# A change to a kernel

A Trainium2 kernel in raw Bass. Each change is traced through the code before it is run; then its result is given, and at the end why.

## The inputs

From the reference program:

~~~python
D_MODEL = 1024
BATCH = 1
SEQ = 256
DEPTH = 2
GRID_W = 64
N_HEADS = 16
N_KV_HEADS = 4
HEAD_DIM = D_MODEL // N_HEADS
GROUP = N_HEADS // N_KV_HEADS
Q_BLOCK = 128
ROPE_THETA = 10000.0
ATTN_QKV = N_HEADS * HEAD_DIM + 2 * N_KV_HEADS * HEAD_DIM
GLA_HEADS = 4
GLA_DK = D_MODEL // 2 // GLA_HEADS
GLA_DV = D_MODEL // GLA_HEADS
GLA_QK = GLA_HEADS * GLA_DK
GLA_V = GLA_HEADS * GLA_DV
GATE_RANK = 16
GATE_TAU = 16.0
GLA_CHUNK = 64
GLA_IN = 2 * GLA_QK + 2 * GLA_V + 2 * GATE_RANK
D_FF = 4 * D_MODEL
N_MIXERS = 2
N_ATTN = (DEPTH + 1) // 2
N_GLA = DEPTH // 2
EPS = 1e-6
N_ATTN_HEADS = 8
ATTN_HEAD_DIM = 64
ATTN_WIDTH = N_ATTN_HEADS * ATTN_HEAD_DIM
MOBA_BLOCK = 256
MOBA_TOPK = 3
Q_CHUNK = 16
CONV_WIDTH = 512
CONV_K = 3
N_BRANCH = 2
SPLIT_SIZES = (ATTN_WIDTH, ATTN_WIDTH, ATTN_WIDTH, CONV_WIDTH, CONV_WIDTH, CONV_WIDTH, D_MODEL, D_MODEL)
IN_COLS = sum(SPLIT_SIZES)
SPLIT_POINTS = tuple(int(s) for s in np.cumsum(SPLIT_SIZES)[:-1])
PEER_HEADS = 8
def setup_inputs(seed=0):
    out = dict(first_inputs(seed))
    for name, value in second_inputs(seed + 1).items():
        if name != "x":
            out[name + "_2"] = value
    return out
def setup_inputs(seed=0):
    import zlib
    import numpy as np
    out = dict(_drawn_inputs(seed))
    spreads = {}
    factors = {'attn_q_norm': 3.731, 'attn_k_norm': 3.43, 'norm2_g_2': 2.878, 'final_g_2': 2.91}
    for name, (base, spread) in spreads.items():
        noise = np.random.default_rng([zlib.crc32(name.encode()), seed]).standard_normal(out[name].shape)
        drawn = base * np.exp(spread * noise) if base else spread * noise
        out[name] = __import__('jax').numpy.asarray(drawn.astype(out[name].dtype))
    for name, factor in factors.items():
        out[name] = (out[name] * factor).astype(out[name].dtype)
    return out
~~~

## The kernel

This version passes the check below. Parts that the changes do not touch are left out, as marked.

~~~python
import math
from contextlib import ExitStack, contextmanager
import numpy as np
import concourse.bass as bass
from concourse import mybir
ALU = mybir.AluOpType
ACT = mybir.ActivationFunctionType
AX = mybir.AxisListType
F32 = mybir.dt.float32
F32R = mybir.dt.float32r
U32 = mybir.dt.uint32
P = 128
D = 1024
S = 256
T = S // P
KC = D // P
HALF = 512
# ... lines 18 to 27 left out
LAYERS = 2
# ... lines 29 to 31 left out
PH, NKEYS, DKEY, TOPK = 8, 128, 128, 16
# ... lines 33 to 37 left out
SHIFT1, SCALE1, GATE1, SHIFT2, SCALE2, GATE2 = range(6)
class Chain:
    def __init__(self, eng, sem):
        self.eng, self.sem, self.n = eng, sem, 0
# ... lines 42 to 47 left out
        for ins in many:
# ... lines 49 to 52 left out
        for ins in many:
# ... lines 54 to 65 left out
class Stage:
    def __init__(self, nc, K, mem, name):
        K.stages += 1
        self.nc, self.K, self.mem, self.name, self.used = nc, K, mem, f"{name}{K.stages}", 0
    def sb(self, name, shape, dt=F32):
        return self.mem.enter_context(self.nc.sbuf_tensor(f"{self.name}_{name}", shape, dt))
# ... lines 72 to 76 left out
    def pool_sem(self, name):
        self.K.pool_sems += 1
        return self.mem.enter_context(self.nc.semaphore(f"{self.name}_{name}",
# ... lines 80 to 85 left out
        st = Stage(nc, K, mem, name)
# ... lines 87 to 90 left out
def ring_view(K, slot, k=KC):
    return K.ring[:, slot, :].rearrange("p (k n) -> p k n", k=k)
def begin_ring(nc, K):
    K.loaded = K.used = 0
    nc.all_engine_barrier(sems_to_clear=range(K.ring_in[0].num, K.ada_out.num + 1))
def start_panels(dma, K, panels, split_done=None, first=None):
    for src, k in panels:
        before = K.loaded - SLOTS
# ... lines 99 to 105 left out
    first = K.used
# ... lines 107 to 122 left out
        loaded, made, gpsimd_own = map(st.sem, ("loaded", "made", "gpsimd_own"))
# ... lines 124 to 139 left out
def row_of(K, layer, n):
    return K.ada_dram[layer, n:n + 1, :].partition_broadcast(P)
def halves(a, n):
    t, h = n // 2, n % 2
    return a[:, 4 * h:4 * h + 4, t * P:(t + 1) * P]
def norm(nc, K, gain=None, hT=None, out=None, panels=(), there=None):
    with stage(nc, K, "norm") as st:
        xn = st.sb("xn", [P, T, D])
        plain = gain is not None or there is not None
        rows = st.sb("rows", [P, D]) if gain is not None else there if there is not None else K.mod[:, 0, :]
        ssq, ms, std, rstd = (st.sb(n, [P, T]) for n in ("ssq", "ms", "std", "rstd"))
        tp = st.ps("tp", [P, 2 * T, HALF])
        squares = tp[:].rearrange("p (t b) n -> p t (b n)", t=T)
        squared, ms_done, std_done, scaled, xn_done, turned, hi_done, loaded, stored, dve_own = map(
            st.sem, ("squared", "ms_done", "std_done", "scaled", "xn_done", "turned", "hi_done", "loaded",
                     "stored", "dve_own"))
# ... lines 156 to 214 left out
        xn = st.sb("xn", [P, T, D])
        ssq, ms, std, rstd = (st.sb(n, [P, 2, T]) for n in ("ssq", "ms", "std", "rstd"))
        tp = st.ps("tp", [P, 2 * T, HALF])
        squares = tp[:].rearrange("p (t b) n -> p t (b n)", t=T)
        (squared, ms_done, std_done, x_done, scaled, xn_done, turned, hi_done, dve_own) = map(
            st.sem, ("squared", "ms_done", "std_done", "x_done", "scaled", "xn_done", "turned", "hi_done", "dve_own"))
# ... lines 221 to 289 left out
def mlp(nc, K, hT, w_in, w_out, conditions, following=(), rows=(), scale=None):
    PAIRS = D_FF // HALF
# ... lines 292 to 294 left out
    panels = take_panels(K, 2 * PAIRS)
# ... lines 296 to 298 left out
    K.loaded = panels[0] + 2 * PAIRS
    layer, c, rows_ada, bias = conditions
    ROWS = ADA // P
# ... lines 302 to 310 left out
        ada_rows = st.sb("ada_rows", [P, 2, STEPS, D])
# ... lines 312 to 479 left out
        self.K, self.sums, self.bank, self.xn, self.squares, self.rows, self.hT = K, sums, bank, xn, squares, rows, hT
        self.ssq = st.sb("tail_ssq", [P, T, 2])
        self.ms, self.std, self.rstd = (st.sb(f"tail_{n}", [P, T]) for n in ("ms", "std", "rstd"))
# ... lines 483 to 506 left out
    def transposes(self, pe, t):
        for h in range(2):
            pe.wait_ge(self.xn_done, 2 * t + h + 1)
            for k in range(4):
                f = (4 * h + k) * P
                mm = pe.transpose(self.bank(2 * t + h)[:, k * P:(k + 1) * P], self.xn[:, t, f:f + P], self.K.ident[:])
            mm.then_inc(self.turned, 1)
# ... lines 514 to 574 left out
def gla(nc, K, A, memory, csum, gain, own_panels, out_panels, following):
# ... lines 576 to 580 left out
    hT, shared, keysT = memory.hT, memory.shared, memory.keysT
    panels = take_panels(K, PANELS + 2)
    z0 = 2 * GLA_H * GLA_DK + 2 * GLA_H * GLA_DV
    steps = [(r, t) for r in range(2) for t in range(T)]
    order = ((0, 1, 2), (3, 2, 1))
    with stage(nc, K, "gla") as st:
# ... lines 587 to 590 left out
        which = st.sb("which", [P, 2])
        decay = st.sb("decay", [P, 2, GLA_H, N_CHUNKS])
        out_gain = st.sb("out_gain", [P, GLA_DV])
        ssq, ms, std, rstd = (st.sb(n, [P, GLA_H, T]) for n in ("ssq", "ms", "std", "rstd"))
# ... lines 595 to 599 left out
        with ExitStack() as early:
            def first(name, shape):
                return early.enter_context(nc.sbuf_tensor(f"{st.name}_{name}", shape, F32))
# ... lines 603 to 608 left out
        def flat(a):
            return a[:].rearrange("p a n -> p (a n)")
# ... lines 611 to 722 left out
                def transposes(m, n):
                    u = (n, 4 + n)[m == 0]
                    if m == 1:
                        pe.wait_ge(ke_done, n + 1)
                        pe.wait_ge(exped, 13 if n >= 2 else 10)
                    else:
                        pe.wait_ge(qe_done, n + 1)
                        pe.wait_ge(moved, n + 1)
                    for h in range(GLA_H):
                        mm = pe.transpose(turn(n)[:, h * P:(h + 1) * P], grown(n)[m][:, h * P:(h + 1) * P], K.ident[:])
                    mm.then_inc(turned, 1)
# ... lines 734 to 994 left out
                def normalise(half):
                    for t in range(T):
                        for h in (2 * half, 2 * half + 1):
                            ins = dve.scalar_tensor_tensor(out=o[:, t, h, :], in0=o[:, t, h, :],
                                                           scalar=rstd[:, h, t:t + 1],
                                                           in1=gate[:, t, h * GLA_DV:(h + 1) * GLA_DV], op0=ALU.mult,
                                                           op1=ALU.mult)
                        ins.then_inc(ready, 1)
# ... lines 1003 to 1042 left out
    PAIRS = N_HEADS // 2
    GROUPS = ((0, 8), (1, N_KV), (0, 8))
    hT, shared, keysT = memory.hT, memory.shared, memory.keysT
    panels = take_panels(K, PANELS + 2)
    scale = HD ** -0.5
# ... lines 1048 to 1059 left out
        ms, std, rstd = (st.sb(n, [P, 3, T, 8]) for n in ("ms", "std", "rstd"))
# ... lines 1061 to 1063 left out
        def flat(a):
            return a[:].rearrange("p a n -> p (a n)")
# ... lines 1066 to 1073 left out
        (scored, shift_done, exp_done, normed, turned, moved, pv_done, o_hi, o_moved, dve_own) = map(
            st.sem, ("scored", "shift_done", "exp_done", "normed", "turned", "moved", "pv_done", "o_hi", "o_moved",
                     "dve_own"))
# ... lines 1077 to 1144 left out
                def transposes(pair):
                    pe.wait_ge(normed, pair + 1)
                    if pair == 0:
                        pe.wait_ge(moved_in, 2 * T)
                    else:
                        pe.wait_ge(moved, pair)
                    for h in (2 * pair, 2 * pair + 1):
                        for t in range(T):
                            for k in range(T):
                                mm = pe.transpose(turn(h)[:, k, t * P:(t + 1) * P],
                                                  probs[:, h % 4, t, k * P:(k + 1) * P], K.ident[:])
                    mm.then_inc(turned, 1)
# ... lines 1157 to 1361 left out
                def normalise(pair):
                    dve.wait_ge(exp_done, 4 * (pair + 1))
                    c = slice(4 * pair, 4 * pair + 4)
                    own(dve.reciprocal(inverse[:, c], total[:, c]))
                    a = probs[:, slots_of(pair), :, :].rearrange("p h t n -> p (h t) n")
                    dve.tensor_tensor(a, a, inverse[:, c].unsqueeze(2).to_broadcast([P, 4, S]),
                                      ALU.mult).then_inc(normed, 1)
# ... lines 1369 to 1398 left out
def block_one(nc, K, A, memory):
# ... lines 1400 to 1415 left out
    norm(nc, K, gain(0, 0), hT=hT, panels=wide(w_qkv, (0, 2)))
    attention(nc, K, A, memory, gain(1, 0), own_panels=wide(w_qkv, (1,)),
              out_panels=wide(w_o, range(2)), following=pairs(0, range(2)))
    mlp(nc, K, hT, A.mlp_w_in[0], A.mlp_w_out[0], conditions(0), following=wide(w_gla, (1, 0, 2, 3)),
        rows=[(memory.shared[:, 0, :], gain(0, 1).partition_broadcast(P))])
    norm(nc, K, hT=hT, there=memory.shared[:, 0, :])
    with nc.sbuf_tensor("csum0", [P, ADA], F32) as csum:
        gla(nc, K, A, memory, csum, gain(1, 1), own_panels=wide(w_gla, (4, 5)),
            out_panels=wide(A.gla_w_o[0], range(2)), following=pairs(1, range(2)))
    mlp(nc, K, hT, A.mlp_w_in[1], A.mlp_w_out[1], conditions(1), following=wide(A.w_in_2[0], range(SLOTS)),
        rows=[(memory.shared[:, 0, :], A.final_norm.rearrange("(a n) -> a n", a=1).partition_broadcast(P)),
              (memory.shared[:, 1, :], row_of(K, 0, SCALE1)),
              (K.mod[:, 0, :], A.norm1_g_2[0:1, :].partition_broadcast(P)),
              (K.mod[:, 1, :], row_of(K, 0, SHIFT1))],
        scale=memory.shared[:, 1, :])
# ... lines 1431 to 1433 left out
        self.K = K
# ... lines 1435 to 1438 left out
        own = Chain(pool, self.own_sem)
# ... lines 1440 to 1448 left out
def mix(nc, K, A, l, hT, shared, keysT, own_panels, following):
    kinds = ["q", "k", "v", "b", "c", "h", 0, 1, 2, 3]
    PANELS = len(kinds)
    panels = take_panels(K, PANELS + 2)
    FIRST, EVERY = 9, 3
    BUFFERS = 4
    scale = HD ** -0.5
    sub_keys = A.keys_turned[l]
    with stage(nc, K, "mix") as st:
        turned = {n: st.sb(n, [P, 4, S]) for n in ("q", "k", "b", "c", "h")}
# ... lines 1459 to 1473 left out
        turn, o = rest[:, 0, 0:3 * P], rest[:, 1, 0:S]
# ... lines 1475 to 1481 left out
            st.sem, ("scored", "bias_done", "shift_done", "exp_done", "normed", "turned_probs", "moved", "pv_done",
                     "o_hi", "o_moved", "merged", "gated", "back", "dve_own"))
# ... lines 1484 to 1490 left out
        with nc.Block(no_gpsimd_drain=True) as block:
# ... lines 1492 to 1500 stand in the diff
                start_panels(sp, K, own_panels, split_done, panels[0])
                start_panels(sp, K, following, split_done, panels[0])
# ... lines 1503 to 1530 left out
                def transposes(h):
                    pe.wait_ge(normed, h + 1)
                    if h >= 1:
                        pe.wait_ge(moved, h)
                    for b in range(3):
                        mm = pe.transpose(turn[:, b * P:(b + 1) * P], probs[:, h % 2, b * P:(b + 1) * P], K.ident[:])
                    mm.then_inc(turned_probs, 1)
                def weigh(h):
                    pe.wait_ge(moved, h + 1)
                    if h == 0:
                        pe.wait_ge(bank_free, 2 * 3)
                    if h >= 2 and h % 2 == 0:
                        pe.wait_ge(o_moved, h // 2)
                    r = h % 2 * HD
                    pe.matmul(o[r:r + HD, :], v[:, 0, h * HD:(h + 1) * HD], probsT[:, h % 2, 0:S],
                              start=True, stop=False, skip_group_check=True)
                    pe.matmul(o[r:r + HD, P:S], v[:, 1, h * HD:(h + 1) * HD], probsT[:, h % 2, S:3 * P],
                              start=False, stop=True, skip_group_check=True).then_inc(pv_done, 1)
# ... lines 1549 to 1596 left out
                def turn_back(t):
                    for b in range(2):
                        pe.wait_ge(gated, 2 * t + b + 1)
                        for k in range(4):
                            f = (4 * b + k) * P
                            mm = pe.transpose(sums[:, t, b, k * P:(k + 1) * P], gates[:, 0, t, f:f + P], K.ident[:])
                        mm.then_inc(back, 1)
# ... lines 1604 to 1690 left out
                def normalise(h):
                    dve.wait_ge(exp_done, T * (h + 1))
                    c = slice(T * h, T * h + T)
                    own(dve.reciprocal(inverse[:, c], total[:, c]))
                    for t in range(T):
                        a, by = probs[:, h % 2, seen[t]], inverse[:, T * h + t:T * h + t + 1]
                        ins = dve.tensor_scalar(a, a, by, None, ALU.mult)
                    ins.then_inc(normed, 1)
# ... lines 1699 to 1727 left out
def experts(nc, K, A, l, shared, keysT, following=()):
    PAIRS = 13
    GROUP = 4
    UNITS = T * PH
    LAST = UNITS - 1
    ALL = UNITS * TOPK
    rows = A.experts_uv.rearrange("l e a d -> (l e) (a d)")
# ... lines 1735 to 1749 stand in the diff
        xn = st.sb("xn", [P, T, D])
        h2T = st.sb("h2T", [P, KC, S])
        scores = st.sb("scores", [P, T, PH, 2 * NKEYS])
        v_slot = st.sb("v_slot", [P, 8, D])
# ... lines 1754 to 1762 left out
        hot = st.sb("hot", [P, 4 * TOPK, TOPK])
# ... lines 1764 to 1766 left out
        best, e, dots, weight = (st.sb(n, [P, UNITS, TOPK]) for n in ("best", "e", "dots", "weight"))
        shift, total, inverse = (st.sb(n, [P, UNITS]) for n in ("shift", "total", "inverse"))
# ... lines 1769 to 1777 stand in the diff
        fourth = st.ps("fourth", [P, 2, HALF])
        made = (first, second)
        turn = (third, second)
        h2_ps = [a[:].rearrange("p b n -> p (b n)") for a in turn]
        def apart(s):
            return first if s < EARLY and s % 2 else fourth
        def ahead(s):
            return max(s - 2 if s <= EARLY else s - 1, -1) + 1
# ... lines 1786 to 1812 stand in the diff
            return slots[:i].count(slots[i])
# ... lines 1814 to 1823 left out
        with nc.Block() as block:
            @block.sync
# ... lines 1826 to 1832 stand in the diff
                sp.wait_ge(res_done, 3)
                sp.dma_start(there[:, 6:KC, :], source[:, 6:KC, :]).then_inc(K.ring_in[panels[2] % SLOTS], 16)
# ... lines 1835 to 1848 stand in the diff
            @block.gpsimd
            def _(pool):
                def gather(i):
                    n, j = divmod(i, TOPK)
                    pool.indirect_dma_start(
                        pair(i), None, rows,
                        bass.IndirectOffsetOnAxis(ap=at[:, n, j:j + 1], axis=0)).then_inc(pair_in[slot_of(i)], 16)
# ... lines 1856 to 1871 stand in the diff
                    if j == 0:
                        pool.wait_ge(at_ready, n + 1)
                    if i == JOIN[0]:
# ... lines 1875 to 1881 stand in the diff
                    if slot_of(i) in slots[0:i]:
                        pool.wait_ge(v_used, before(i) + 1)
                    gather(i)
            @block.vector
            def _(dve):
                own = Chain(dve, dve_own)
# ... lines 1888 to 1915 stand in the diff
                    own.several(dve.tensor_scalar(half[:, 0, 0, ks], best_at[:, 0, ks], bits, None,
# ... lines 1917 to 1974 left out
                def choose_beside(n, j, many=2):
# ... lines 1976 to 2025 left out
                    else:
                        dve.tensor_scalar(at[:, n:n + many, :], expert_f[:, 0:many], float(l * EXPERTS), None,
                                          ALU.add).then_inc(at_ready, many)
                def unit(n):
                    if n % PH == 0:
                        dve.wait_ge(h2_there, n // PH + 1)
                    for j in range(TOPK):
                        i = n * TOPK + j
# ... lines 2034 to 2049 stand in the diff
                            weigh(i // GROUP)
                weighed = [0]
                def weigh(g):
                    n, k = divmod(g, TOPK // GROUP)
                    some = slice(k * GROUP, (k + 1) * GROUP)
                    if k == 0:
                        dve.wait_ge(e_done, n + 1)
                        own(dve.reciprocal(inverse[:, n:n + 1], total[:, n:n + 1]))
                        own(dve.tensor_scalar(e[:, n, :], e[:, n, :], inverse[:, n:n + 1], None, ALU.mult))
                    dve.wait_ge(gelu_done, g + 1)
                    dve.tensor_tensor(weight[:, n, some], dots[:, n, some], e[:, n, some],
                                      ALU.mult).then_inc(weight_done, 1)
                    weighed[0] = g + 1
# ... lines 2063 to 2093 stand in the diff
                also = scores[:, 0, 4:PH, :].rearrange("p h n -> p (h n)")
                dve.wait_ge(weight_done, ALL // GROUP)
                for n, i in enumerate(BY_DVE):
                    by = weight[:, LAST, i % TOPK:i % TOPK + 1]
                    if n == 0:
                        dve.tensor_scalar(also, v_row(i), by, None, ALU.mult).then_inc(v_by_dve, 1)
# ... lines 2100 to 2108 left out
            def _(act):
                own = Chain(act, act_own)
                def square(t, n):
                    act.wait_ge(x_done, 2 * t + n + 1)
                    own(act.activation(made[t][:, n, :], K.x[:, t, n * HALF:(n + 1) * HALF], ACT.Square,
                                       accum_out=ssq[:, 2 * t + n:2 * t + n + 1]))
                    act.sem_inc(sq_done, 1)
                def spread(t):
# ... lines 2117 to 2130 stand in the diff
                    if s >= 2:
                        act.wait_ge(scored, s - 1)
                    act.activation(q[:, s % 2, cut(t)], apart(s)[:, 0, cut(t)],
                                   ACT.Copy).then_inc(q_moved, 1)
                def move_scores(s):
                    c, t = steps[s]
                    act.wait_ge(scored, s + 1)
                    a = c % 2 * NKEYS
                    act.activation(scores[:, t, c // 2, a:a + NKEYS], apart(s)[:, 1, cut(t)],
                                   ACT.Copy).then_inc(scores_moved, 1)
# ... lines 2141 to 2144 left out
                def weights(n):
                    late = LATE[n] if n < len(LATE) else ()
                    for k in range(TOPK // GROUP):
# ... lines 2148 to 2150 left out
                        act.activation(some, some, ACT.Gelu_apprx_tanh).then_inc(gelu_done, 1)
                        act.wait_ge(weight_done, g + 1)
                        if g * GROUP >= TOPK:
                            act.wait_ge(v_used, GROUP * (g + 1) - TOPK)
                        for i in range(GROUP * g, GROUP * g + GROUP):
                            if i in BY_DVE:
# ... lines 2157 to 2162 stand in the diff
                            move_scores(EARLY + g - 1)
                act.activation(std[:, T:T + 1], K.ident[:, 0:1], ACT.Sqrt)
# ... lines 2165 to 2176 stand in the diff
                move_queries(2)
                move_queries(3)
                move_scores(2)
# ... lines 2180 to 2196 stand in the diff
                        gates(1)
                    elif n % 2:
# ... lines 2199 to 2204 left out
            def _(pe):
                def residual(t, n, some):
# ... lines 2207 to 2209 left out
                    for k in some:
                        mm = pe.matmul(made[t][:, n, :], yT[:, k, t * P:(t + 1) * P],
                                       ring_view(K, out_panels[n] % SLOTS)[:, k, :], start=k == 0, stop=k == KC - 1)
                    if (t, n, some.stop) == (1, 0, 6):
# ... lines 2214 to 2225 stand in the diff
                        pe.wait_ge(K.ring_in[panels[c // 4] % SLOTS], arrived(panels[c // 4]))
                    if c == PH and some.start == 0:
                        pe.wait_ge(part_in, 16)
                    if c == 0:
                        if some.start == 0:
                            pe.wait_ge(act_moved, t + 1)
# ... lines 2232 to 2241 left out
                def score(s):
                    c, t = steps[s]
                    pe.wait_ge(q_moved, s + 1)
                    if ahead(s):
                        pe.wait_ge(scores_moved, ahead(s))
                    pe.matmul(apart(s)[:, 1, cut(t)], q[:, s % 2, cut(t)], keysT[:, c, :],
                              start=True, stop=True).then_inc(scored, 1)
                def weighted(n, k):
                    for j in range(k * GROUP, (k + 1) * GROUP):
# ... lines 2251 to 2253 left out
                        pe.wait_ge(diagonal_ready, i + 1)
                        for b in range(2):
                            mm = pe.matmul(y[n // PH][:, b, :], diagonal[:, j, :],
# ... lines 2257 to 2293 stand in the diff
                            score(EARLY + g - 1)
# ... lines 2295 to 2300 stand in the diff
        self.keysT = self.outer.enter_context(nc.sbuf_tensor(f"keysT{l}", [P, 2 * PH, P], F32))
        self.shared = self.outer.enter_context(nc.sbuf_tensor(f"shared{l}", [P, 2, D], F32))
        self.hT = Parts(self.inner, nc, f"mix{l}_hT", [P, KC, S])
def block_two(nc, K, A, memory):
    def wide(w, panels):
        return [(columns(w, n), KC) for n in panels]
    for l in range(LAYERS):
# ... lines 2308 to 2310 left out
        keysT, hT = memory.keysT, memory.hT
        with memory.inner:
            if l:
                norm(nc, K, hT=hT, panels=wide(w_in, range(2, SLOTS)))
            mix(nc, K, A, l, hT, memory.shared, keysT, own_panels=wide(w_in, range(SLOTS, 10)),
                following=[(w, 4) for w in proj] + wide(w_out, range(2)) + wide(w_query, range(2)))
        with memory.outer:
            experts(nc, K, A, l, memory.shared, keysT,
                    following=wide(A.w_in_2[l + 1], range(2)) if l + 1 < LAYERS else ())
        memory = None
def program(nc, A, out):
    K = Kept()
    K.stages = K.pool_sems = 0
    K.ada_dram = nc.dram_tensor("ada_rows", (LAYERS, 6, D), F32, kind="Internal").ap()
    with ExitStack() as kept:
        def sb(name, shape, dt=F32):
            return kept.enter_context(nc.sbuf_tensor(name, shape, dt))
# ... lines 2328 to 2333 stand in the diff
        K.places = sb("places", [P, TOPK])
        K.ring_in = [kept.enter_context(nc.semaphore(f"ring_in{n}")) for n in range(SLOTS)]
        K.keys_in = kept.enter_context(nc.semaphore("keys_in"))
        K.mod_in = kept.enter_context(nc.semaphore("mod_in"))
        K.ada_out = kept.enter_context(nc.semaphore("ada_out"))
        K.rows_in = kept.enter_context(nc.semaphore("rows_in"))
        memory = Layer(nc, 0)
        block_one(nc, K, A, memory)
        block_two(nc, K, A, memory)
# ... lines 2343 to 2349 stand in the diff
    inv = np.float32(10000.0) ** (-np.arange(0, half, 2, dtype=np.float32) / np.float32(half))
# ... lines 2351 to 2355 left out
def kernel(**inputs):
# ... lines 2357 to 2361 left out
    A = Kept()
    arrays = {}
    def declare(name, a):
        arrays[f"in_{name}_dram"] = a
        return nc.dram_tensor(f"in_{name}_dram", a.shape, _mybir.dt.from_np(a.dtype), kind="ExternalInput").ap()
    ins = {name: declare(name, _np.ascontiguousarray(inputs[name])) for name in _INS}
    ins["experts_uv"] = declare("experts_uv", _np.stack([inputs["expert_u_2"], inputs["expert_v_2"]], axis=2))
    turned = _np.asarray(inputs["sub_keys_2"]).reshape(LAYERS, 2 * PH, NKEYS, P).transpose(0, 3, 1, 2)
# ... lines 2370 to 2375 stand in the diff
    A.__dict__.update(ins)
# ... lines 2377 to 2380 left out
~~~

## The check

Each version is built for the chip and then run in the instruction-level simulator with its race detector on. The run must end, and the outputs must be finite and agree with the reference within bounds. A version can fail by a data race, a semaphore race, a deadlock, NaN or inf, wrong values, a read of memory that it has not written, or a refusal by the build. The simulator fills memory that was never written with NaN and refuses most reads of bytes that still belong to an earlier tile. The race detector takes semaphore waits and drains, with what follows from them, as order. Queue order serves between TensorE's matmuls and transposes, except in the row-tile case below; on another engine it does not order a compute instruction's write after an earlier compute instruction's read, whatever the distance. It also counts as data races, when nothing orders them, two engines on one PSUM bank and 32-partition quadrant, reads included; two matmuls from different row tiles of one tiling mode into one bank and quadrant; and two Pool instructions in which different Q7 cores both read or both write the same 16 partitions, the cores being counted from each operand's start partition. A wait on an engine's compute instruction covers its earlier compute instructions. Most reads of SBUF or PSUM bytes last written under another tensor's name are refused, padding included.

## Change 1, to the kernel above

~~~diff
--- before.py
+++ after.py
@@ -1492,9 +1492,11 @@
             @block.sync
             def _(sp):
                 sp.dma_start(conv_cols[:], A.conv_turned[l]).then_inc(small_in, 16)
-                sp.dma_start(K.mod[:, 0, :], A.norm2_g_2[l:l + 1, :].partition_broadcast(P)).then_inc(K.mod_in, 16)
+                sp.dma_start(K.cols[:, 0, :], A.norm2_turned[l]).then_inc(K.mod_in, 16)
                 sp.wait_ge(K.ada_out, 16 * (l + 1))
-                sp.dma_start(K.mod[:, 1, :], row_of(K, l, SHIFT2)).then_inc(K.mod_in, 16)
+                for n, r in ((1, SHIFT2), (2, SCALE2)):
+                    sp.dma_start(K.cols[:, n, :], K.ada_dram[l, r, :].rearrange("(k p) -> p k", p=P)
+                                 ).then_inc(K.mod_in, 16)
                 for n in range(2):
                     some = slice(n * PH, (n + 1) * PH)
                     sp.dma_start(keysT[:, some, :], sub_keys[:, some, :]).then_inc(K.keys_in, 16)
@@ -1735,15 +1737,20 @@
     BY_DVE = range(ALL - 2, ALL)
     out_panels, panels = take_panels(K, 2), take_panels(K, SLOTS)
     queries = [(A.w_query_2[l][:, n * HALF:(n + 1) * HALF].rearrange("(k p) n -> p k n", p=P), KC) for n in (2, 3)]
-    steps = [(4 * panel + c, t) for panel, t in ((0, 0), (1, 0), (0, 1), (2, 0), (1, 1), (3, 0), (2, 1), (3, 1))
-             for c in range(4)]
-    EARLY = PH
+    steps = [(c, t) for cs, t in ((range(6), 0), (range(4), 1), (range(6, 12), 0), (range(4, 8), 1),
+                                  (range(12, 16), 0), (range(8, 16), 1)) for c in cs]
+    EARLY = 6
     FIRST, MORE = PAIRS - 4, PAIRS - 2
-    JOIN = (2 * FIRST, 2 * FIRST + 2 + 3 * MORE)
-    BORROWED = JOIN[1] + 2 + 5 * PAIRS
-    slots = [*(2 * [*range(FIRST)]), *range(FIRST, MORE), *(3 * [*range(MORE)]), *range(MORE, PAIRS)]
+    JOIN = (2 * FIRST, 2 * FIRST + 2 + 4 * MORE)
+    BORROWED = JOIN[1] + 2 + 4 * PAIRS
+    slots = [*(2 * [*range(FIRST)]), *range(FIRST, MORE), *(4 * [*range(MORE)]), *range(MORE, PAIRS)]
     slots += [n % PAIRS for n in range(ALL - len(slots))]
-    LATE = [range(n, n + TOPK // GROUP) for n in range(EARLY, 2 * T * PH, TOPK // GROUP)]
+    LATE = [range(n, min(n + TOPK // GROUP, len(steps))) for n in range(EARLY, len(steps), TOPK // GROUP)]
+    CHOICES = {}
+    for unit, many, first, dots in ((1, 1, 5, 6), (2, 1, 11, 14), (3, 1, 25, 14),
+                                    *((n, 2, (n // 2 - 1) * 2 * TOPK + TOPK // 2, TOPK) for n in range(4, T * PH, 2))):
+        for step in range(TOPK):
+            CHOICES.setdefault(first + step * dots // TOPK, []).append((unit, step, many))
     with stage(nc, K, "experts") as st:
         yT = shared[:].rearrange("p r n -> p (r n)").rearrange("p (k n) -> p k n", k=KC)
         u_first = st.sb("u_first", [P, 2, D])
@@ -1769,9 +1776,23 @@
         ssq, base, std, rstd = (st.sb(n, [P, 2 * T]) for n in ("ssq", "base", "std", "rstd"))
         diagonal = st.sb("diagonal", [P, TOPK, P])
         extra = st.sb("extra", [P, 2, D])
-        factor1, scale2 = v_slot[:, 6, :], v_slot[:, 7, :]
+        factor1 = v_slot[:, 6, :]
+        gain2, shift2 = K.cols[:, 0, :], K.cols[:, 1, :]
+        product = hot[:].rearrange("p g j -> p (g j)")
         factor2, scaled = xn[:, 0, :], xn[:, 1, :]
         scale1 = scores[:, 0, 0:4, :].rearrange("p h n -> p (h n)")
+        ones = st.sb("ones", [P, P])
+        row_sources = [K.ada_dram[l, GATE2:GATE2 + 1, :]]
+        row_targets = [factor2]
+        if following:
+            row_sources += [A.norm1_g_2[l + 1:l + 2, :], K.ada_dram[l + 1, SHIFT1:SHIFT1 + 1, :],
+                            K.ada_dram[l + 1, SCALE1:SCALE1 + 1, :]]
+            row_targets += [K.mod[:, 0, :], K.mod[:, 1, :], scale1]
+        ROWS = len(row_sources)
+        row_parts = [slice(64 * (r // 2), 64 * (r // 2) + 1) for r in range(ROWS)]
+        row_places = [keysT[row_parts[r], r % 2 * PH:(r % 2 + 1) * PH, :].rearrange("p h n -> p (h n)")
+                      for r in range(ROWS)]
+        SPREAD = {TOPK // GROUP * PH - 2: range(0, min(2, ROWS)), TOPK // GROUP * PH - 1: range(2, ROWS)}
         first = st.ps("first", [P, 2, HALF])
         second = st.ps("second", [P, 2, HALF])
         third = st.ps("third", [P, 2, HALF])
@@ -1786,27 +1807,28 @@
         def cut(t):
             return slice(t * P, (t + 1) * P)
         def scores_for(n):
-            return {0: 2, 1: 4, 2: 8, 4: 16, 6: 24, 8: 24, 10: 24}.get(n, len(steps))
+            return {0: 2, 1: 4, 2: 6, 3: 12, 4: 16, 6: 24, 8: 24, 10: 24, 12: 28}.get(n, len(steps))
         y = (first, fourth)
         pair_in = [st.pool_sem(f"pair_in{n}") for n in range(PAIRS)]
-        (factor_in, mod_in, res_done, x_done, sq_done, base_done, std_done, scaled_x, xn_done, turned, act_moved,
+        (factor_in, res_done, x_done, sq_done, base_done, std_done, gain_there, root_spread, turned, act_moved,
          upper_moved, h2_there, first_one, first_eight, res_part, part_in) = map(
-            st.sem, ("factor_in", "mod_in", "res_done", "x_done", "sq_done", "base_done", "std_done", "scaled_x",
-                     "xn_done", "turned", "act_moved", "upper_moved", "h2_there", "first_one", "first_eight", "res_part",
+            st.sem, ("factor_in", "res_done", "x_done", "sq_done", "base_done", "std_done", "gain_there",
+                     "root_spread", "turned", "act_moved", "upper_moved", "h2_there", "first_one", "first_eight", "res_part",
                      "part_in"))
         (q_done, q_moved, scored, scores_moved, at_ready, shift_done, e_done, dots_done, gelu_done, weight_done,
-         diagonal_ready, v_used, v_by_dve, factor2_in, next_in, act_own, dve_own) = map(
+         diagonal_ready, v_used, v_by_dve, ones_there, rows_there, row_spread, row_in, act_own, dve_own) = map(
             st.sem, ("q_done", "q_moved", "scored", "scores_moved", "at_ready", "shift_done", "e_done", "dots_done",
-                     "gelu_done", "weight_done", "diagonal_ready", "v_used", "v_by_dve", "factor2_in", "next_in",
+                     "gelu_done", "weight_done", "diagonal_ready", "v_used", "v_by_dve", "ones_there", "rows_there", "row_spread", "row_in",
                      "act_own", "dve_own"))
         def ring_pair(panel, n):
             return K.ring[:, panel % SLOTS, n * 2 * D:(n + 1) * 2 * D]
         def flat(a):
             return a.rearrange("p a d -> p (a d)")
         early = [flat(u_first[:]), flat(v_slot[:, 0:2, :]), flat(v_slot[:, 2:4, :]), flat(v_slot[:, 4:6, :]),
-                 flat(extra[:]), flat(shared[:]), flat(v_slot[:, 6:8, :]), flat(K.mod[:]), flat(xn[:]),
+                 flat(extra[:]), flat(K.mod[:]), flat(xn[:]), flat(shared[:]), flat(v_slot[:, 6:8, :]),
                  *(ring_pair(panels[n // 2], n % 2) for n in range(4))]
-        late = early[0:7] + [ring_pair(panels[2 + n // 2], n % 2) for n in range(4)] + early[11:]
+        late = (early[0:5] + [ring_pair(panels[2], n) for n in range(2)] + early[7:9]
+                + [ring_pair(panels[3], n) for n in range(2)] + early[11:])
         def slot_of(i):
             return slots[i]
         def turn_of(i):
@@ -1826,7 +1848,6 @@
             def _(sp):
                 sp.wait_ge(K.ada_out, 16 * (l + 1))
                 sp.dma_start(factor1, row_of(K, l, GATE1)).then_inc(factor_in, 16)
-                sp.dma_start(scale2, row_of(K, l, SCALE2)).then_inc(mod_in, 16)
                 sp.wait_ge(res_part, 1)
                 there, (source, _) = ring_view(K, panels[2] % SLOTS), queries[0]
                 sp.dma_start(there[:, 0:6, :], source[:, 0:6, :]).then_inc(part_in, 16)
@@ -1835,14 +1856,10 @@
                 K.loaded += 1
                 sp.wait_ge(res_done, 4)
                 start_panels(sp, K, queries[1:2])
-                sp.wait_ge(v_used, BORROWED)
-                sp.dma_start(factor2, row_of(K, l, GATE2)).then_inc(factor2_in, 16)
+                sp.wait_ge(scored, len(steps))
+                for source, there in zip(row_sources, row_places):
+                    sp.dma_start(there, source).then_inc(rows_there, 16)
                 if following:
-                    sp.dma_start(K.mod[:, 0, :], A.norm1_g_2[l + 1:l + 2, :].partition_broadcast(P)
-                                 ).then_inc(next_in, 16)
-                    sp.dma_start(K.mod[:, 1, :], row_of(K, l + 1, SHIFT1)).then_inc(next_in, 16)
-                    sp.wait_ge(at_ready, UNITS)
-                    sp.dma_start(scale1, row_of(K, l + 1, SCALE1)).then_inc(next_in, 16)
                     sp.wait_ge(v_used, 1 + max(i for i in range(ALL) if slot_of(i) >= MORE))
                     sp.wait_ge(pair_in[slot_of(ALL - 1)], pair_arrived(ALL - 1))
                     start_panels(sp, K, following)
@@ -1856,16 +1873,12 @@
                 pool.wait_ge(first_one, 1)
                 gather(0)
                 pool.wait_ge(first_eight, 1)
-                for i in range(1, 5):
+                for i in range(1, 7):
                     gather(i)
                 pool.wait_ge(res_done, 2 * T)
-                gather(5)
+                gather(7)
                 pool.wait_ge(x_done, 2 * T)
-                gather(6)
                 pool.wait_ge(at_ready, 1)
-                pool.wait_ge(xn_done, 2 * T)
-                gather(7)
-                pool.wait_ge(h2_there, T)
                 gather(8)
                 for i in range(FIRST, ALL):
                     n, j = divmod(i, TOPK)
@@ -1875,7 +1888,7 @@
                         pool.wait_ge(q_done, steps.index((3, 1)) + 1)
                     elif i == JOIN[1]:
                         pool.wait_ge(q_done, steps.index((7, 1)) + 1)
-                    elif i == BORROWED + 7:
+                    elif i == BORROWED + 5:
                         pool.wait_ge(q_done, steps.index((11, 1)) + 1)
                     elif i == BORROWED + 9:
                         pool.wait_ge(q_done, steps.index((15, 1)) + 1)
@@ -1888,28 +1901,24 @@
                 def add(t, n):
                     dve.wait_ge(res_done, 2 * t + n + 1)
                     f = slice(n * HALF, (n + 1) * HALF)
-                    own(dve.tensor_tensor(xn[:, t, f], made[t][:, n, :], factor1[:, f], ALU.mult))
-                    dve.tensor_tensor(K.x[:, t, f], K.x[:, t, f], xn[:, t, f], ALU.add).then_inc(x_done, 1)
+                    own(dve.tensor_tensor(product[:, f], made[t][:, n, :], factor1[:, f], ALU.mult))
+                    dve.tensor_tensor(K.x[:, t, f], K.x[:, t, f], product[:, f], ALU.add).then_inc(x_done, 1)
                 def first_half(t):
                     dve.wait_ge(sq_done, 2 * t + 1)
                     dve.tensor_scalar(base[:, t:t + 1], ssq[:, 2 * t:2 * t + 1], 1.0 / D, EPS, ALU.mult,
                                       ALU.add).then_inc(base_done, 1)
-                def normalise(t):
+                def spread_root(t):
                     dve.wait_ge(std_done, t + 1)
                     own(dve.reciprocal(rstd[:, t:t + 1], std[:, t:t + 1]))
                     dve.wait_ge(x_done, 2 * t + 2)
-                    for f in (0, HALF):
-                        dve.scalar_tensor_tensor(
-                            out=xn[:, t, f:f + HALF], in0=K.x[:, t, f:f + HALF], scalar=rstd[:, t:t + 1],
-                            in1=K.mod[:, 0, f:f + HALF], op0=ALU.mult, op1=ALU.mult).then_inc(scaled_x, 1)
-                    for f in (0, HALF):
-                        dve.wait_ge(scaled_x, 1 + 2 * t + f // HALF + 1)
-                        dve.tensor_tensor(xn[:, t, f:f + HALF], xn[:, t, f:f + HALF], K.mod[:, 1, f:f + HALF],
-                                          ALU.add).then_inc(xn_done, 1)
-                    if t == 0:
-                        dve.wait_ge(turned, 2)
-                        dve.tensor_copy(halves(h2T, 1),
-                                        turn[0][:, 1, :].rearrange("p (k n) -> p k n", k=4)).then_inc(upper_moved, 1)
+                    dve.tensor_scalar(diagonal[:, t, :], K.ident[:], rstd[:, t:t + 1], None,
+                                      ALU.mult).then_inc(root_spread, 1)
+                def take_upper():
+                    dve.wait_ge(turned, 2)
+                    for k in range(4, KC):
+                        ins = dve.tensor_scalar(h2T[:, k, cut(0)], turn[0][:, 1, (k - 4) * P:(k - 3) * P],
+                                                gain2[:, k:k + 1], shift2[:, k:k + 1], ALU.mult, ALU.add)
+                    ins.then_inc(upper_moved, 1)
                 def experts_of(ks, width, wanted_by):
                     k = ks.stop - ks.start
                     bits = {8: 3, TOPK: 4}[width]
@@ -2034,16 +2043,10 @@
                         dve.wait_ge(pair_in[slot_of(i)], pair_arrived(i))
                         dve.tensor_tensor_reduce(u_row(i), u_row(i), h2_ps[n // PH], 1.0, 0.0, ALU.mult,
                                                  ALU.add, dots[:, n, j:j + 1]).then_inc(dots_done, 1)
-                        if GROUP <= i < GROUP + 6:
-                            for step in range(3 * (i - GROUP), min(3 * (i - GROUP) + 3, TOPK)):
-                                choose_beside(1, step, many=1)
-                        first, step = divmod(i - TOPK // 2, 2 * TOPK)
-                        if first == 0:
-                            step -= 2
-                        if first >= 0 and 0 <= step < TOPK and 2 * first + 3 < UNITS:
-                            choose_beside(2 * first + 2, step)
-                        if i == GROUP - 1:
-                            weigh(0)
+                        for chosen, step, many in CHOICES.get(i, ()):
+                            choose_beside(chosen, step, many)
+                        if n == 0 and j % GROUP == GROUP - 1:
+                            weigh(i // GROUP)
                         if j % GROUP == (0 if n < 4 else 1) and i // GROUP > weighed[0]:
                             weigh(i // GROUP - 1)
                         if n == LAST and j in (TOPK - GROUP - 1, TOPK - 1):
@@ -2063,31 +2066,32 @@
                 def give_x(t, sums_of):
                     own(dve.tensor_tensor(scaled, sums_of, factor2, ALU.mult))
                     own(dve.tensor_tensor(K.x[:, t, :], K.x[:, t, :], scaled, ALU.add))
-                dve.wait_ge(K.mod_in, 32 * (l + 1))
-                dve.wait_ge(mod_in, 16)
-                dve.scalar_tensor_tensor(out=K.mod[:, 0, :], in0=scale2, scalar=1.0, in1=K.mod[:, 0, :],
-                                         op0=ALU.add, op1=ALU.mult).then_inc(scaled_x, 1)
-                dve.wait_ge(scaled_x, 1)
+                dve.memset(ones[:], 1.0).then_inc(ones_there, 1)
+                dve.wait_ge(K.mod_in, 48 * (l + 1))
+                dve.scalar_tensor_tensor(out=gain2, in0=K.cols[:, 2, :], scalar=1.0, in1=gain2, op0=ALU.add,
+                                         op1=ALU.mult).then_inc(gain_there, 1)
+                dve.wait_ge(gain_there, 1)
                 dve.wait_ge(factor_in, 16)
                 add(0, 0)
                 first_half(0)
                 add(0, 1)
-                normalise(0)
+                spread_root(0)
+                take_upper()
                 choose_first_eight()
                 add(1, 0)
                 all_sums()
                 first_half(1)
                 add(1, 1)
                 choose_second_eight()
-                normalise(1)
+                spread_root(1)
                 for n in range(LAST):
                     unit(n)
                     if n == PH + 3:
                         dve.wait_ge(v_used, TOPK * PH)
-                        dve.wait_ge(factor2_in, 16)
+                        dve.wait_ge(row_in, 2)
                         give_x(0, y[0][:].rearrange("p b n -> p (b n)"))
                 if following:
-                    dve.wait_ge(next_in, 16 * 3)
+                    dve.wait_ge(row_in, 2 * ROWS)
                     own(dve.scalar_tensor_tensor(out=K.mod[:, 0, :], in0=scale1, scalar=1.0, in1=K.mod[:, 0, :],
                                                  op0=ALU.add, op1=ALU.mult))
                 unit(LAST)
@@ -2117,14 +2121,14 @@
                     act.wait_ge(base_done, t + 1)
                     act.activation(std[:, t:t + 1], ssq[:, 2 * t + 1:2 * t + 2], ACT.Sqrt, scale=1.0 / D,
                                    bias=base[:, t:t + 1]).then_inc(std_done, 1)
-                def take_turned(t, n=0):
+                def take_turned(t, n):
                     act.wait_ge(turned, 2 * t + n + 1)
-                    act.activation(halves(h2T, 2 * t + n), turn[t][:, n, :].rearrange("p (k n) -> p k n", k=4),
-                                   ACT.Copy).then_inc((act_moved, upper_moved)[n], 1)
-                def copy_h2(t):
-                    act.wait_ge(act_moved, t + 1)
-                    act.wait_ge(upper_moved, t + 1)
-                    act.activation(h2_ps[t], xn[:, t, :], ACT.Copy).then_inc(h2_there, 1)
+                    if (t, n) == (0, 0):
+                        act.wait_ge(gain_there, 1)
+                    for k in range(4 * n, 4 * n + 4):
+                        ins = act.activation(h2T[:, k, cut(t)], turn[t][:, n, k % 4 * P:(k % 4 + 1) * P], ACT.Identity,
+                                             scale=gain2[:, k:k + 1], bias=shift2[:, k:k + 1])
+                    ins.then_inc((act_moved, upper_moved)[n], 1)
                 def move_queries(s):
                     c, t = steps[s]
                     act.wait_ge(q_done, s + 1)
@@ -2157,6 +2161,13 @@
                                 continue
                             act.activation(diagonal[:, i % TOPK, :], K.ident[:], ACT.Copy,
                                            scale=weight[:, n, i % TOPK:i % TOPK + 1]).then_inc(diagonal_ready, 1)
+                        for r in SPREAD.get(g, ()):
+                            for b in range(2):
+                                act.wait_ge(row_spread, 2 * r + b + 1)
+                                if r == 0:
+                                    act.wait_ge(v_used, BORROWED)
+                                act.activation(row_targets[r][:, b * HALF:(b + 1) * HALF], fourth[:, b, :],
+                                               ACT.Copy).then_inc(row_in, 1)
                         if k < len(late):
                             move_queries(late[k])
                         if EARLY < EARLY + g <= len(steps):
@@ -2165,12 +2176,11 @@
                 square(0, 0)
                 square(0, 1)
                 spread(0)
-                take_turned(0)
+                take_turned(0, 0)
                 move_queries(0)
                 move_queries(1)
                 move_scores(0)
                 move_scores(1)
-                copy_h2(0)
                 square(1, 0)
                 square(1, 1)
                 spread(1)
@@ -2180,17 +2190,12 @@
                 gates(0)
                 move_queries(4)
                 move_scores(3)
+                take_turned(1, 0)
+                take_turned(1, 1)
                 move_queries(5)
                 move_scores(4)
-                take_turned(1, 0)
-                take_turned(1, 1)
-                copy_h2(1)
-                move_queries(6)
+                act.activation(std[:, T:T + 1], K.ident[:, 0:1], ACT.Gelu_apprx_tanh)
                 move_scores(5)
-                act.activation(std[:, T:T + 1], K.ident[:, 0:1], ACT.Gelu_apprx_tanh)
-                move_queries(7)
-                move_scores(6)
-                move_scores(7)
                 for n in range(LAST):
                     weights(n)
                     if n == 0:
@@ -2214,12 +2219,19 @@
                         mm.then_inc(res_part, 1)
                     if some.stop == KC:
                         mm.then_inc(res_done, 1)
-                def transposes(t, n):
-                    pe.wait_ge(xn_done, 2 * t + n + 1)
-                    for k in range(4):
-                        f = (4 * n + k) * P
-                        mm = pe.transpose(turn[t][:, n, k * P:(k + 1) * P], xn[:, t, f:f + P], K.ident[:])
-                    mm.then_inc(turned, 1)
+                def transposes(t):
+                    pe.wait_ge(root_spread, t + 1)
+                    for k in range(KC):
+                        mm = pe.matmul(turn[t][:, k // 4, k % 4 * P:(k % 4 + 1) * P], K.x[:, t, k * P:(k + 1) * P],
+                                       diagonal[:, t, :], start=True, stop=True)
+                        if k % 4 == 3:
+                            mm.then_inc(turned, 1)
+                def turn_back(t):
+                    pe.wait_ge(act_moved, t + 1)
+                    pe.wait_ge(upper_moved, t + 1)
+                    for k in range(KC):
+                        mm = pe.transpose(turn[t][:, k // 4, k % 4 * P:(k % 4 + 1) * P], h2T[:, k, cut(t)], K.ident[:])
+                    mm.then_inc(h2_there, 1)
                 def project_step(s, some=range(KC)):
                     c, t = steps[s]
                     if c % 4 == 0 and some.start == 0:
@@ -2257,37 +2269,42 @@
                                            v_row(i)[:, b * HALF:(b + 1) * HALF],
                                            start=n % PH == 0 and j == 0, stop=False, skip_group_check=True)
                         mm.then_inc(v_used, 1)
+                def spread_row(r, b):
+                    if (r, b) == (0, 0):
+                        pe.wait_ge(ones_there, 1)
+                        pe.wait_ge(scores_moved, len(steps))
+                    pe.wait_ge(rows_there, 16 * ROWS)
+                    if r:
+                        pe.wait_ge(row_in, 2 * (r - 1) + b + 1)
+                    pe.matmul(fourth[:, b, :], ones[row_parts[r], :], row_places[r][:, b * HALF:(b + 1) * HALF],
+                              start=True, stop=True).then_inc(row_spread, 1)
                 residual(0, 0, range(0, KC))
                 residual(0, 1, range(0, KC))
                 residual(1, 0, range(0, 6))
-                transposes(0, 0)
-                transposes(0, 1)
+                transposes(0)
                 project_step(0)
                 project_step(1)
                 pe.wait_ge(K.keys_in, 32 * l + 32)
                 score(0)
                 score(1)
                 residual(1, 0, range(6, KC))
+                turn_back(0)
                 residual(1, 1, range(0, KC))
                 project_step(2)
                 project_step(3)
                 score(2)
                 project_step(4)
                 score(3)
+                transposes(1)
                 project_step(5)
                 score(4)
-                transposes(1, 0)
-                transposes(1, 1)
-                project_step(6)
+                turn_back(1)
                 score(5)
-                project_step(7)
-                score(6)
-                score(7)
                 pe.wait_ge(scores_moved, EARLY)
                 for n in range(UNITS):
                     late = LATE[n] if n < len(LATE) else ()
                     if n == PH:
-                        pe.wait_ge(scores_moved, len(steps))
+                        pe.wait_ge(row_in, 2 * ROWS)
                     for k in range(TOPK // GROUP):
                         g = n * TOPK // GROUP + k
                         if EARLY < EARLY + g <= len(steps):
@@ -2295,6 +2312,9 @@
                         if k < len(late):
                             project_step(late[k])
                         weighted(n, k)
+                        for r in SPREAD.get(g, ()):
+                            for b in range(2):
+                                spread_row(r, b)
 class Layer:
     def __init__(self, nc, l):
         self.outer, self.inner = ExitStack(), ExitStack()
@@ -2328,6 +2348,7 @@
         K.ring = sb("ring", [P, SLOTS, PANEL])
         K.x = sb("x", [P, T, D])
         K.mod = sb("mod", [P, 2, D])
+        K.cols = sb("cols", [P, 3, KC])
         K.ident = sb("ident", [P, P])
         K.ada = sb("ada", [P, LAYERS, ADA // P])
         K.far = sb("far", [P, 3 * P])
@@ -2343,7 +2364,7 @@
         norm(nc, K, A.final_g_2.rearrange("(a n) -> a n", a=1), out=out)
 _INS = ["x", "norm_mix", "norm_mlp", "attn_w_qkv", "attn_q_norm", "attn_k_norm", "attn_w_o", "gla_w_in",
         "gla_w_gate_up", "gla_b_gate", "gla_out_norm", "gla_w_o", "mlp_w_in", "mlp_w_out", "final_norm",
-        "c_2", "norm1_g_2", "norm2_g_2", "b_ada_2", "w_in_2", "w_attn_proj_2",
+        "c_2", "norm1_g_2", "b_ada_2", "w_in_2", "w_attn_proj_2",
         "w_conv_proj_2", "w_out_2", "w_query_2", "final_g_2"]
 def rope_table():
     half = HD // 2
@@ -2370,6 +2391,8 @@
     ins["keys_turned"] = declare("keys_turned", _np.ascontiguousarray(turned))
     turned = _np.asarray(inputs["conv_w_2"]).reshape(LAYERS, CONV_K, 4, P).transpose(0, 3, 1, 2)
     ins["conv_turned"] = declare("conv_turned", _np.ascontiguousarray(turned))
+    turned = _np.asarray(inputs["norm2_g_2"]).reshape(LAYERS, KC, P).transpose(0, 2, 1)
+    ins["norm2_turned"] = declare("norm2_turned", _np.ascontiguousarray(turned))
     turned = _np.asarray(inputs["w_ada_2"]).transpose(0, 2, 1).reshape(LAYERS, P, ADA // P, D)
     ins["ada_turned"] = declare("ada_turned", _np.ascontiguousarray(turned))
     ins["rope_table"] = declare("rope_table", rope_table())
~~~

### Trace

1. Hunks in order.
- `mix`, sync: K.mod DMAs become three into the new `K.cols`, all on `K.mod_in` (48 per layer).
- `experts` constants: new `steps` order, `EARLY` 8 to 6, `JOIN`, `BORROWED`, `slots`, `LATE`, and a `CHOICES` table.
- Buffers: `product` on `hot`, `ones`, `row_sources`/`row_targets`/`row_places` on keysT, `SPREAD`.
- `scores_for`, semaphores, and the `early`/`late` pair tables.
- Sync: GATE2 and next-layer rows now land in keysT (`rows_there`).
- Pool: gathers 1 to 8 wait on fewer things.
- DVE: `spread_root`, `take_upper`; choosing driven by `CHOICES`; extra `weigh` in unit 0.
- ACT: per-column gain and shift; row copies out of `fourth`.
- PE: transposes by a rstd diagonal, `turn_back`, `spread_row`.
- Program: `K.cols`; `norm2_turned` replaces `norm2_g_2`.

2. `K.mod_in`. One 16 for norm2 plus two 16s per layer gives 48, matching `dve.wait_ge(K.mod_in, 48 * (l + 1))`. The waits ask for the whole sum, so no partial count can pass. gain2 is written before `gain_there`; ACT waits on it before its first use. The column loads from ada_dram step 128 elements in the last dim. The Trainium skill, on DMA, says a strided last dim lowers to one descriptor per element, here 1024 per DMA, far below 65,535 per engine. Whether the builder demands anything more is not printed.

3. Slots. FIRST=9, MORE=11, JOIN=(18, 64), BORROWED=118. `slots` is 18 + 2 + 44 + 2 = 66 entries, then n%13, so 118 is slot 0 and 123 is slot 5. `late[5:7]` is panels[2], and gather 123 = `BORROWED + 5` waits for q_done of (11,1). Gather 127 is slot 9, panels[3], and waits for (15,1). The early uses of K.mod and xn end at 110 and 111. Both tables have 13 entries. Gather 7 overwrites `shared` after `res_done` 4; gather 8 overwrites factor1 after `x_done` 4. Slot reuse holds on these lines.

4. First projections. `transposes(t)` multiplies K.x by diag(rstd) after `root_spread`, which DVE raises after x_done 2t+2. Its PSUM is third for t=0, and second for t=1 once add(1,·) has read it and square(1,·) has written it. `turn_back` waits act_moved and upper_moved, so readers are finished before the same banks are rewritten. ACT's order take_turned(1,·), move_queries(5), move_scores(4) fits PE's transposes(1), project_step(5), score(4). This prologue has no cycle in view.

5. Row spreading. SPREAD has keys 30 and 31. PE issues `spread_row` after weighted g=30, when score 31 (g=26) is already issued. keysT is overwritten after `scored` 32. Rows 2 and 3 sit on partition 64, a different row tile from rows 0 and 1, but `pe.wait_ge(row_in, 2 * (r - 1) + b + 1)` waits for ACT's copy, hence for the earlier matmul. ACT's write to xn and K.mod follows v_used 118. Both operands of a row matmul start on the same partition. Sound.

6. New step order against `scores_for`. Indices: (0..5,0) 0-5; (0..3,1) 6-9; (6..11,0) 10-15; (4..7,1) 16-19; (12..15,0) 20-23; (8..15,1) 24-31. Unit 3 uses chunks 6 and 7, indices 10 and 11, so 12 is right. Units 4,5 use indices 12-15, so 16; units 6,7 use 20-23, so 24. The values are right as data requirements.

7. When are those counts reached? On ACT, `if EARLY < EARLY + g <= len(steps): move_scores(EARLY + g - 1)` stands at the end of group g, so score s moves at g = s - 5. Before it, in the same group, stands `act.wait_ge(weight_done, g + 1)`. Score 11 therefore moves in g=6, after weight_done 7, i.e. after DVE's `weigh(6)`.

8. When does DVE run `weigh(6)`? In unit 0 the new line does weigh(0..3) at i=3, 7, 11, 15, leaving weighed=4. At i=16, 4 > 4 fails. At i=20, 5 > 4 gives weigh(4); at i=24 weigh(5); at i=28 weigh(6). So scores_moved can be at most 11 until DVE passes i=28.

9. When does DVE need 12? CHOICES puts unit 3 at 25 + step*14//16: step 0 at i=25, step 4 at 28, step 5 at 29. The choices loop precedes the weigh lines in each iteration. So steps 0 to 4 run before weigh(6). The question is whether an early step waits on `scores_for(3)` = 12. The body of `choose_beside` is left out, so the waiting step is not visible; but choosing begins from the scores, and its single count per unit is the one that covers them.

10. Does the later schedule give a second reading? Unit 4 starts at i=40 and needs 16: score 15 moves at g=10, behind weigh(10) at i=44. By i=40 only weigh(8), done at i=36, has happened, giving 14. Unit 6 starts at i=72 and needs 24: g=18, and for n=4 weigh(18) falls at i=77. So these would need the wait at step 5 and step 6 or later.

11. With the former EARLY of 8, the same starts met the counts exactly: at i=40 weigh(8) gave 8+8=16, and at i=72 weigh(16) (i=69) gave 24. That fits a wait at the first step. The change lowers EARLY by 2 but leaves the starts of units 4 and up where they were, so the supply is two scores short; unit 3 at 25 is one short.

12. Is there another supplier of `scores_moved`? The ACT prologue moves only scores 0 to 5, and the rest come one per group. PE cannot help: score(11) at its g=6 follows weighted of g=5, and the move itself is on ACT behind weight_done 7. The cycle is DVE at i=25 on scores_moved 12, ACT's move of score 11 in g=6 behind weight_done 7, and weight_done 7 on DVE's i=28.

13. Weighing. Slots, rows, PSUM reuse and K.cols close. The unit 3 cycle comes first and is independent of timing if the choosing waits at its early steps, as the exact old counts suggest. The hidden step of that wait is the remaining doubt. The forecast is a deadlock, DVE stuck at dot 25.

Verdict before the run: it deadlocks (chance of passing: 29 in 100).

### Result

The version was refused by the build.

~~~text
ValueError: Your last dimension for ada_rows ap.ap=[[1, 128], [128, 8]] isn't contiguous! This results in O(n) DMAs for 1 element each. Fix or silence with `dma_start(..., allow_slow_non_contiguous=True)` or `with nc.allow_non_contiguous_dma(reason=...)`, which add [1, 1] padding
  line 2363, in program: block_two(nc, K, A, memory)
  line 2335, in block_two: mix(nc, K, A, l, hT, memory.shared, keysT, own_panels=wide(w_in, range(SLOTS, 10)),
  line 1492, in mix: @block.sync
  line 1498, in _: sp.dma_start(K.cols[:, n, :], K.ada_dram[l, r, :].rearrange("(k p) -> p k", p=P)
~~~

## Trying a fix

The build refuses the SHIFT2 and SCALE2 column loads of `mix`: `rearrange("(k p) -> p k", p=P)` gives `[[1, 128], [128, 8]]`, whose last dimension steps 128 elements. Each of the 1024 values of a DMA becomes a transfer of its own. The change introduced this by wanting these rows down the partitions in `K.cols`. A repair has to read DRAM in contiguous runs and turn them on chip. `(k p) -> k p` reads eight runs of 128; both rows fill 16 partitions, and one matmul with the identity gives 128 by 16. Doing it in `experts` costs no memory: `diagonal[:, TOPK - 1, :]` and `fourth` are unused at its start. `norm2_turned` is already turned on the host, and the later row loads are contiguous, so neither has the slip.

~~~diff
--- before.py
+++ after.py
@@ -1495,7 +1495,4 @@
                 sp.dma_start(K.cols[:, 0, :], A.norm2_turned[l]).then_inc(K.mod_in, 16)
                 sp.wait_ge(K.ada_out, 16 * (l + 1))
-                for n, r in ((1, SHIFT2), (2, SCALE2)):
-                    sp.dma_start(K.cols[:, n, :], K.ada_dram[l, r, :].rearrange("(k p) -> p k", p=P)
-                                 ).then_inc(K.mod_in, 16)
                 for n in range(2):
                     some = slice(n * PH, (n + 1) * PH)
@@ -1811,7 +1808,7 @@
         y = (first, fourth)
         pair_in = [st.pool_sem(f"pair_in{n}") for n in range(PAIRS)]
-        (factor_in, res_done, x_done, sq_done, base_done, std_done, gain_there, root_spread, turned, act_moved,
+        (cols_turned, factor_in, res_done, x_done, sq_done, base_done, std_done, gain_there, root_spread, turned, act_moved,
          upper_moved, h2_there, first_one, first_eight, res_part, part_in) = map(
-            st.sem, ("factor_in", "res_done", "x_done", "sq_done", "base_done", "std_done", "gain_there",
+            st.sem, ("cols_turned", "factor_in", "res_done", "x_done", "sq_done", "base_done", "std_done", "gain_there",
                      "root_spread", "turned", "act_moved", "upper_moved", "h2_there", "first_one", "first_eight", "res_part",
                      "part_in"))
@@ -1848,4 +1845,7 @@
             def _(sp):
                 sp.wait_ge(K.ada_out, 16 * (l + 1))
+                for n, r in enumerate((SHIFT2, SCALE2)):
+                    sp.dma_start(diagonal[n * KC:(n + 1) * KC, TOPK - 1, :],
+                                 K.ada_dram[l, r, :].rearrange("(k p) -> k p", p=P)).then_inc(K.mod_in, 16)
                 sp.dma_start(factor1, row_of(K, l, GATE1)).then_inc(factor_in, 16)
                 sp.wait_ge(res_part, 1)
@@ -2069,5 +2069,7 @@
                 dve.memset(ones[:], 1.0).then_inc(ones_there, 1)
                 dve.wait_ge(K.mod_in, 48 * (l + 1))
-                dve.scalar_tensor_tensor(out=gain2, in0=K.cols[:, 2, :], scalar=1.0, in1=gain2, op0=ALU.add,
+                dve.wait_ge(cols_turned, 1)
+                dve.tensor_copy(shift2, fourth[:, 0, 0:KC])
+                dve.scalar_tensor_tensor(out=gain2, in0=fourth[:, 0, KC:2 * KC], scalar=1.0, in1=gain2, op0=ALU.add,
                                          op1=ALU.mult).then_inc(gain_there, 1)
                 dve.wait_ge(gain_there, 1)
@@ -2279,4 +2281,7 @@
                     pe.matmul(fourth[:, b, :], ones[row_parts[r], :], row_places[r][:, b * HALF:(b + 1) * HALF],
                               start=True, stop=True).then_inc(row_spread, 1)
+                pe.wait_ge(K.mod_in, 48 * (l + 1))
+                pe.matmul(fourth[:, 0, 0:2 * KC], diagonal[0:2 * KC, TOPK - 1, :], K.ident[0:2 * KC, 0:2 * KC],
+                          start=True, stop=True).then_inc(cols_turned, 1)
                 residual(0, 0, range(0, KC))
                 residual(0, 1, range(0, KC))
@@ -2349,5 +2354,5 @@
         K.x = sb("x", [P, T, D])
         K.mod = sb("mod", [P, 2, D])
-        K.cols = sb("cols", [P, 3, KC])
+        K.cols = sb("cols", [P, 2, KC])
         K.ident = sb("ident", [P, P])
         K.ada = sb("ada", [P, LAYERS, ADA // P])
~~~

Every DRAM run is now 128 contiguous elements, and `K.mod_in` still totals 48 per layer. `gain_there` follows the shift copy on DVE, and `root_spread` keeps `project_step(0)` off `fourth` until DVE has read it. One more semaphore is a new cost. The larger risk is what the build error hid: the choosing of units 3, 4 and 6 may wait for scores behind weights not yet made, a deadlock if the left-out body waits at an early step. Chance of passing: 50 in 100.

The patched version deadlocked.

~~~text
DeadlockException: Deadlock detected!
simulate(): machine quiescent with 50 timeline(s) still parked — deadlock:
  core 0 I-16134: parked on DeviceAcquire { device: Engine { engine: DVE, component: WAIT_STAGE }, role: OTHER, parts: DeviceParts { mask: 65535, mode: 0 } }
  core 0 I-16135: parked on DeviceAcquire { device: Engine { engine: DVE, component: WAIT_STAGE }, role: OTHER, parts: DeviceParts { mask: 65535, mode: 0 } }
  core 0 I-5512: parked on SemWait { wait: SyncWait { sync_type: semaphore, id: 169, ant_name: Some("experts10_scored"), wait_mode: sem_ge_imm, wait_value: Some(32), wait_reg: None }, receive_overhead_ns: 0 }
  core 0 I-5661: parked on SemWait { wait: SyncWait { sync_type: semaphore, id: 178, ant_name: Some("experts10_v_used"), wait_mode: sem_ge_imm, wait_value: Some(25), wait_reg: None }, receive_overhead_ns: 8 }
[cut]
~~~

### A second try, on top of the first

The first fault is gone: the version builds, and the hidden cycle of steps 7 to 12 now shows. The message, cut after four entries, has `scored` short of 32 and a wait for `v_used` 25. That is the wait of gather 35, which reuses the slot of 24, so PE has not used pair 24, the first of group 6. Unit 3 wants 12 scores; ACT moves the twelfth in group 6 behind `weight_done` 7, and DVE calls `weigh(6)` only at dot 28, while unit 3 starts at 25. Unit 4 (start 40) wants 16, behind `weigh(10)` at dot 44; unit 6 (start 72) wants 24, behind `weigh(18)` at 77. The starts need 29, 45 and 78. Unit 3 takes 7 dots, ending at 35, since `weigh(8)` at 36 likely depends on its gates.

~~~diff
--- before.py
+++ after.py
@@ -1745,6 +1745,7 @@
     LATE = [range(n, min(n + TOPK // GROUP, len(steps))) for n in range(EARLY, len(steps), TOPK // GROUP)]
     CHOICES = {}
-    for unit, many, first, dots in ((1, 1, 5, 6), (2, 1, 11, 14), (3, 1, 25, 14),
-                                    *((n, 2, (n // 2 - 1) * 2 * TOPK + TOPK // 2, TOPK) for n in range(4, T * PH, 2))):
+    for unit, many, first, dots in ((1, 1, 5, 6), (2, 1, 11, 14), (3, 1, 29, 7),
+                                    *((n, 2, (n // 2 - 1) * 2 * TOPK + TOPK // 2 + {4: 5, 6: 6}.get(n, 0), TOPK)
+                                      for n in range(4, T * PH, 2))):
         for step in range(TOPK):
             CHOICES.setdefault(first + step * dots // TOPK, []).append((unit, step, many))
~~~

Each choosing now starts one dot after the `weigh` that lets ACT move its last score, wherever its wait stands. The steps run over dots 29 to 35, 45 to 60 and 78 to 93, so they do not overlap and end before gathers 48, 64 and 96 need them. The risks are the left-out order of the gates on ACT, and races or value errors in the row spreading and column turning, which the stopped run did not fully reach. Chance of passing: 62 in 100.

The patched version passed the check.

The pass confirms that the two patches together suffice in the simulator; the patched version was not run on a chip. They cure both faults, giving up the column loads' overlap with `mix` and earlier choosing. Putting `weigh` before the choices would allow starts one dot sooner. "Each choosing now starts one dot after the `weigh`" holds only for units 3, 4 and 6. The stopped run had passed the column turning of the layer it was in, since pair 23's use lies behind it, but it compared no values. "A repair has to read DRAM in contiguous runs" is too strict: the message also offers an allowance, at the cost of one transfer per element. "End before gathers 48, 64 and 96 need them" is too strong for the last two. Gathers 64 and 96 may be ready once pairs 52 and 83 are used, and then they wait for `at_ready`; only the dots 64 and 96 come after the choosing, which ends at dots 60 and 93. That units 4 and 6 needed their shifts, and that unit 3 needed 7 dots, rests on left-out lines and was not tested alone.

## Why change 1 failed

In a raw Bass kernel like this one the builder refuses a source whose last dimension is not contiguous unless the call carries an allowance or stands under `nc.allow_non_contiguous_dma`; the rule is in its message. The Trainium skill's DMA page gives the cost, one descriptor per element, and advises a contiguous last dimension. Before the change `SHIFT2` went to `K.mod` in `mix` and `SCALE2` to `scale2` in `experts`, each as a contiguous row broadcast over the partitions.

The second fault has another rule: a wait by DVE may ask only for scores that ACT can move without a later `weigh` of DVE. Group g of ACT moves its score behind `weight_done` g + 1, so the starts in `CHOICES` depend on `EARLY`. With `EARLY` at 8 the starts of units 4 and 6 met their counts exactly. The body of `choose_beside` and the wait of DVE are not printed, and the message is cut; that DVE stood on `scores_moved` is inferred from the stop in group 6 and from the pass after the starts were moved.

On a chip. The build refuses this version, so no program exists and nothing reaches a chip.

The trace in hindsight. Step 2 stopped short. It saw that "The column loads from ada_dram step 128 elements in the last dim", cited one descriptor per element, compared 1024 with 65,535, and then closed on "Whether the builder demands anything more is not printed." Only the hang limit was tested; the DMA page's advice to make the last dim contiguous was left aside. The printed `rearrange("(k p) -> p k", p=P)`, passed with no allowance beside it, and the contrast with host-turned `norm2_turned` and `conv_turned`, marked the place.

The verdict named the wrong first failure, but the deadlock was real. Once the build accepted the program, the run stopped in group 6, where steps 7 to 9 and 12 put it. A finished `weigh(g)` lets the count reach g + 6, so 11 at i=25 where unit 3 needs 12. The patched version starts that unit at 29, after `weigh(6)`. The shortages of step 10 were moved out of the way as well, but no run met them. A small slip is in step 1: gathers 1 to 4 wait as they did before, and only gathers 5 to 8 wait on fewer things.

To carry over. When a change adds a DMA with a rearranged or strided access pattern, write out its [step, count] pairs: in a raw Bass kernel like this one, a last dimension that isn't contiguous, such as the step of 128 here, is refused by this builder unless the call carries the allowance or stands under `nc.allow_non_contiguous_dma`. Check this before tracing any schedule, and then trace the schedule all the same: a build refusal can hide a deadlock and does not disprove it.
